# A change to a kernel

A Trainium2 kernel in raw Bass for eight cores. Each change is traced through the code before it is run; then its result is given, and at the end why.

## The inputs

From the reference program:

~~~python
D_MODEL = 1024
BATCH = 8
SEQ = 2048
DEPTH = 1
A_WIDTH = D_MODEL // 2
A_GROUPS = 8
A_GROUP_DIM = A_WIDTH // A_GROUPS
CHUNK = 128
B_WIDTH = D_MODEL // 2
HYENA_ORDER = 2
SHORT_CONV = 3
FILTER_EMB = 33
FILTER_HIDDEN = 64
N_DIRS = 2
DECAY_TARGET = 1e-2
FAST_DECAY_PCT = 0.3
SLOW_DECAY_PCT = 1.5
DECAY_SHIFT = 0.05
N_BRANCHES = 2
D_FF = 4 * D_MODEL
EPS = 1e-6
IN_COLS = 2 * A_WIDTH + (HYENA_ORDER + 1) * B_WIDTH + N_BRANCHES * D_MODEL
def setup_inputs(seed: int = 0) -> dict:
    key = jax.random.key(seed)
    ks = jax.random.split(key, 32)
    nrm = lambda k, s, sc: jax.random.normal(k, s, jnp.float32) * sc
    gain = lambda k, s: 1.0 + 0.02 * jax.random.normal(k, s, jnp.float32)
    Dp = DEPTH
    return {
        "x": nrm(ks[0], (BATCH, SEQ, D_MODEL), 1.0),
        "g_pre_mix": gain(ks[1], (Dp, D_MODEL)),
        "w_in": nrm(ks[2], (Dp, D_MODEL, IN_COLS), D_MODEL ** -0.5),
        "a_v_gain": gain(ks[3], (Dp, A_WIDTH)),
        "a_w_s": nrm(ks[4], (Dp, A_GROUPS, CHUNK, CHUNK), CHUNK ** -0.5),
        "a_b_s": gain(ks[5], (Dp, A_GROUPS, CHUNK)),
        "w_out_a": nrm(ks[6], (Dp, A_WIDTH, D_MODEL), A_WIDTH ** -0.5),
        "b_conv_w": nrm(ks[7], (Dp, SHORT_CONV, (HYENA_ORDER + 1) * B_WIDTH), SHORT_CONV ** -0.5),
        "b_conv_b": nrm(ks[8], (Dp, (HYENA_ORDER + 1) * B_WIDTH), 0.02),
        "b_filt_w1": nrm(ks[9], (Dp, FILTER_EMB, FILTER_HIDDEN), FILTER_EMB ** -0.5),
        "b_filt_b1": nrm(ks[10], (Dp, FILTER_HIDDEN), 0.02),
        "b_filt_f1": gain(ks[11], (Dp, FILTER_HIDDEN)),
        "b_filt_w2": nrm(ks[12], (Dp, FILTER_HIDDEN, FILTER_HIDDEN), FILTER_HIDDEN ** -0.5),
        "b_filt_b2": nrm(ks[13], (Dp, FILTER_HIDDEN), 0.02),
        "b_filt_f2": gain(ks[14], (Dp, FILTER_HIDDEN)),
        "b_filt_w3": nrm(ks[15], (Dp, FILTER_HIDDEN, HYENA_ORDER * N_DIRS * B_WIDTH), FILTER_HIDDEN ** -0.5),
        "b_skip": nrm(ks[16], (Dp, HYENA_ORDER, B_WIDTH), 1.0),
        "w_out_b": nrm(ks[17], (Dp, B_WIDTH, D_MODEL), B_WIDTH ** -0.5),
        "w_o": nrm(ks[18], (Dp, D_MODEL, D_MODEL), D_MODEL ** -0.5),
        "g_post_mix": gain(ks[19], (Dp, D_MODEL)),
        "g_pre_ffn": gain(ks[20], (Dp, D_MODEL)),
        "w_ff1": nrm(ks[21], (Dp, D_MODEL, D_FF), D_MODEL ** -0.5),
        "w_ff2": nrm(ks[22], (Dp, D_FF, D_MODEL), D_FF ** -0.5),
        "g_post_ffn": gain(ks[23], (Dp, D_MODEL)),
    }
~~~

## The kernel

This version passes the check below. Parts that the changes do not touch are left out, as marked.

~~~python
import math
from contextlib import ExitStack
import numpy as np
import ml_dtypes
import concourse.bass as bass
import concourse.mybir as mybir
from concourse.bass_utils import run_bass_kernel_spmd
F32 = mybir.dt.float32
BF16 = mybir.dt.bfloat16
AF = mybir.ActivationFunctionType
ALU = mybir.AluOpType
L = 2048
# ... lines 13 to 15 left out
KB = 1024
# ... lines 17 to 20 left out
S_SS1, S_MV, S_BN, S_PW, S_M, S_H, S_F, S_FB1, S_FB2, S_F16 = 0, 32, 64, 76, 80, 96, 112, 128, 129, 130
# ... lines 22 to 36 left out
def build_program():
# ... lines 38 to 57 left out
    sel_d = dt_in("sel", [34, 2, 128], BF16)
    tabS_d = dt_in("tabS", [128, 7, 128], BF16)
    FT_d = dt_in("FT", [128, 32, 256], BF16)
# ... lines 61 to 73 left out
    with ExitStack() as es:
        ARENA = 204 * KB
        AR = es.enter_context(nc.sbuf_tensor("arena", [128, ARENA // 2], BF16))
        PS = es.enter_context(nc.psum_tensor("ps", [128, 8, 512], F32))
# ... lines 78 to 80 left out
        stats = es.enter_context(nc.sbuf_tensor("stats", [128, 136], F32))
# ... lines 82 to 86 left out
        def view(off, shape, dtype):
            esz = 4 if dtype == F32 else 2
            n = math.prod(shape[1:])
            assert off % 4 == 0 and off + n * esz <= ARENA
            ap = AR[0:shape[0], off // 2: off // 2 + n * esz // 2]
            if dtype != BF16:
                ap = ap.bitcast(dtype)
            if len(shape) == 3:
                ap = ap.rearrange("p (a b) -> p a b", a=shape[1])
            elif len(shape) == 4:
                ap = ap.rearrange("p (a b c) -> p a b c", a=shape[1], b=shape[2])
            return ap
# ... lines 99 to 101 left out
        def sem(name):
            return es.enter_context(nc.semaphore(name))
        def sems(name, n):
            return [sem("%s%d" % (name, b)) for b in range(n)]
        psb = lambda b: PS[:, b, :]
        pspair = lambda s: PS[:, 2 * s:2 * s + 2, :].rearrange("p a b -> p (a b)")
        psp = lambda b: PS[:, b:b + 2, :].rearrange("p a b -> p (a b)")
        psT = lambda b, k: PS[:, b, :].bitcast(BF16)[:, 0:k * 128].rearrange("p (k t) -> p k t", k=k)
        stc = lambda c: stats[:, c:c + 1]
        cpc = lambda c: colp[:, c:c + 1]
        xnT = view(0, [128, 8, L], BF16)
        FT = view(32 * KB, [128, 32, 256], BF16)
# ... lines 114 to 134 left out
        fb = [stats[:, S_FB1:S_FB1 + 1], stats[:, S_FB2:S_FB2 + 1]]
        fc = [colp[:, C_F1:C_F1 + 1], stats[:, S_F16:S_F16 + 1]]
        hr = ring(48, 4, [128, 2, 2 * 512], BF16)
        sqr = ring(160, 2, [128, 1024], BF16)
        fE = ring(84, 2, [128, 512], F32)
        fsum = [view(o * KB, [128, 512], F32) for o in (196, 200)]
        stA = ring(180, 3, [128, 1024], BF16)
        skipRow, sdRow, skP = ring(164, 3, [2, 512], F32)
        skipHL = view(198 * KB, [34, 512], BF16)
        sel = view(202 * KB, [34, 2, 128], BF16)
        HY_COL = [2048, 1024, 1536]
        hwb = [view(o * KB, [128, 8, 512], BF16) for o in (112, 120, 112)]
        hpc = ring(128, 3, [128, 1024], F32)
        hob = ring(140, 2, [128, L], BF16)
        z_tok = view(96 * KB, [128, NT, 512], BF16)
        x1_tok = view(80 * KB, [128, NT, 512], BF16)
        x2_tok = view(96 * KB, [128, NT, 512], BF16)
        HY_DST = [z_tok, x1_tok, x2_tok]
        Az = ring(148, 4, [128, 2, 512], BF16)
        Ak = ring(156, 4, [128, 2, 512], BF16)
        KS = ring(164, 2, [128, 2, 512], F32)
        Pr = ring(172, 2, [128, 2, 512], BF16)
# ... lines 157 to 162 stand in the diff
        bsel = view(203 * KB, [104, 512], BF16)
        y_aT = view(112 * KB, [128, 4, L], BF16)
        wbU = view(64 * KB, [128, 8, 512], BF16)
        wbV = view(72 * KB, [128, 8, 512], BF16)
        guv = ring(128, 3, [128, 1024], F32)
        wsT = view(200 * KB, [128, 8, 128], BF16)
        vnb = ring(140, 4, [128, 512], BF16)
        ya = ring(144, 3, [128, 512], BF16)
        mergedT = view(148 * KB, [128, 8, L], BF16)
        woa, wob = ring(80, 2, [128, 4, D], BF16)
        wg = ring(180, 2, [128, 8, 2, 128], BF16)
        sga = ring(64, 2, [128, 512], F32)
        sgb = ring(68, 2, [128, 512], F32)
        m1 = ring(72, 2, [128, 512], F32)
        m2 = ring(76, 2, [128, 512], F32)
        wo = view(128 * KB, [128, 8, D], BF16)
        GpmRow = view(144 * KB, [128, D], F32)
        rowP2 = view(188 * KB, [128, 2048], F32)
        GpreRow, GpfRow = rowP2[:, 0:1024], rowP2[:, 1024:2048]
        wff2 = view(0, [128, 32, D], BF16)
        fT = view(64 * KB, [128, 32, 512], BF16)
        w1b = [view(o * KB, [128, 8, 256], BF16) for o in (196, 200, 184)]
        hnT = mergedT
        tmp = ring(112, 4, [128, D], F32)
        hsb = ring(180, 2, [128, D], BF16)
        hv = [view((96 + 4 * i if i < 4 else 4 * i - 16) * KB, [128, D], F32) for i in range(NT)]
        consts, small_ld, norm_ld, filt_ld = sem("consts"), sem("small_ld"), sem("norm_ld"), sem("filt_ld")
        skip_ld, tab_ld, w3_ld = map(sem, ("skip_ld", "tab_ld", "w3_ld"))
        xt_ld = sems("xt_ld", 8)
        s1_sq, s1_xs, s1_tr, s1_cp = map(sem, ("s1_sq", "s1_xs", "s1_tr", "s1_cp"))
        n_sd, n_rs = sem("n_sd"), sem("n_rs")
        f_wa, f_wm, f_wp, f_p1, f_p2, f_a, f_sin, f_e, f_q, f_hs = map(
            sem, ("f_wa", "f_wm", "f_wp", "f_p1", "f_p2", "f_a", "f_sin", "f_e", "f_q", "f_hs"))
        f_hp, f_E, f_h, f_sq, f_ss, f_nm, f_A, f_Ae, f_sd, f_nr, f_sk, f_nc, f_cs = map(
            sem, ("f_hp", "f_E", "f_h", "f_sq", "f_ss", "f_nm", "f_A", "f_Ae", "f_sd", "f_nr", "f_sk", "f_nc", "f_cs"))
        stA_st = sems("stA_st", 3)
        hy_wb = sems("hy_wb", 3)
        hy_ed, hy_ee, hy_p, hy_pc, hy_e, hy_w, hy_o, hy_ob, hy_t, hy_cp = map(
            sem, ("hy_ed", "hy_ee", "hy_p", "hy_pc", "hy_e", "hy_w", "hy_o", "hy_ob", "hy_t", "hy_cp"))
        st_p, st_e = sem("st_p"), sem("st_e")
# ... lines 203 to 212 stand in the diff
            sem, ("g_ya", "g_yb", "g_pa", "g_pb", "g_sa", "g_sb", "g_m1", "g_m2", "g_m"))
        wff1_cv, wff2_cv = sem("wff1_cv"), sem("wff2_cv")
        wff2_ld = sems("wff2_ld", 4)
        w1b_ld = sems("w1b_ld", 3)
        hv_ld = sems("hv_ld", 4)
        m_p, m_sq, p_sd, p_rs, m_tmp, m_h, h_sq, h_sd, h_rs, h_sb, h_t, h_cp = map(
            sem, ("m_p", "m_sq", "p_sd", "p_rs", "m_tmp", "m_h", "h_sq", "h_sd", "h_rs", "h_sb", "h_t", "h_cp"))
        f1_p, f1_r, f1_f, f2_p, o_tmp, o_w = map(
            sem, ("f1_p", "f1_r", "f1_f", "f2_p", "o_tmp", "o_w"))
        out_st, h_st = sems("out_st", 4), sems("h_st", 6)
        def wait_past(e, s, n):
            if n > 0:
                e.wait_ge(s, n)
        def wait_stores(e, ring_sems, n):
            for b in range(len(ring_sems)):
                wait_past(e, ring_sems[b], 16 * ring_count(n, b, len(ring_sems)))
        def sync_program(sp):
            def store_A(a, dst):
                sp.dma_start(out=dst, in_=stA[a % 3]).then_inc(stA_st[a % 3], 16)
            def load_Ak(o, q):
                m = 16 * o + q
                wait_past(sp, lp_k, 2 * (m - 3))
                sp.dma_start(out=Ak[m % 4], in_=rows_of(Dk[o], q)).then_inc(Ak_ld[m % 4], 16)
# ... lines 236 to 263 left out
            for i in range(NT):
                wait_past(sp, xt_ld[i % 8], 16 * (i // 8))
                sp.dma_start(out=xt[i], in_=x[i * 128:(i + 1) * 128, :]).then_inc(xt_ld[i % 8], 16)
                if i == 3:
# ... lines 268 to 270 left out
                    sp.dma_start(out=sel, in_=sel_d).then_inc(norm_ld, 16)
# ... lines 272 to 316 left out
            sp.wait_ge(a_t, NT)
# ... lines 318 to 374 left out
        def gpsimd_program(pl):
            def projection(g):
                for hf in range(2):
                    c0 = HY_COL[g] + hf * 256
                    pl.dma_start(out=hwb[g][:, :, hf * 256:(hf + 1) * 256], in_=w_in_v[:, :, c0:c0 + 256]
                                 ).then_inc(hy_wb[g], 16)
            def convert_ff1(n0, n1):
                for fp in range(n0, n1):
                    pl.dma_start(out=wff1s_d[fp].rearrange("p (k c) -> p k c", k=8),
                                 in_=w_ff1_v[:, :, fp * 256:(fp + 1) * 256]).then_inc(wff1_cv, 16)
            def load_ff2(c):
                pl.dma_start(out=wff2[:, c * 4:(c + 1) * 4, :], in_=w_ff2_v[:, c * 4:(c + 1) * 4, :]
                             ).then_inc(wff2_ld[c // 2], 16)
            def convert_ff2(c):
                pl.dma_start(out=wff2s_d[c].rearrange("p (k c) -> p k c", k=4),
                             in_=w_ff2_v[:, c * 4:(c + 1) * 4, :]).then_inc(wff2_cv, 16)
            def load_wg(j):
                for ab in range(2):
                    c0 = 2560 + ab * 1024 + j * 128
                    pl.dma_start(out=wg[j % 2][:, :, ab, :], in_=w_in_v[:, :, c0:c0 + 128]).then_inc(wg_ld[j % 2], 16)
            def gate_root(j):
# ... lines 396 to 403 stand in the diff
            for o in range(2):
                pl.memset(fsum[o], 0.0).then_inc(f_ss, 1)
            for w in range(32):
                pl.wait_ge(f_sq, w + 1)
                for d in range(2):
                    pl.wait_ge(f_ss, 2 * w + d + 2 if w or d else 2)
                    pl.tensor_tensor(out=fsum[w % 2], in0=fsum[w % 2], in1=sqr[w % 2][:, d * 512:(d + 1) * 512], op=ALU.add
                                     ).then_inc(f_ss, 1)
                if w == 9:
                    pl.wait_ge(s1_xs, 4)
                    projection(0)
                if w == 11:
                    projection(1)
                if w == 14:
                    pl.wait_ge(s1_xs, 8)
                    pl.dma_start(out=FT, in_=FT_d).then_inc(tab_ld, 16)
                if w >= 17 and w % 3 == 2:
                    convert_ff1(w // 3 - 5, w // 3 - 4)
            pl.wait_ge(f_nm, 1)
            pl.dma_start(out=wsT, in_=wsT_d).then_inc(gate_ld, 16)
            pl.wait_ge(f_A, 32)
            pl.wait_ge(f_sq, 32)
            pl.dma_start(out=IT, in_=IT_d).then_inc(tab_ld, 16)
            pl.wait_ge(hy_p, 8)
            projection(2)
            pl.wait_ge(st_p, 4)
            pl.wait_ge(s1_xs, NT)
            pl.dma_start(out=wbU, in_=w_in_v[:, :, 0:512]).then_inc(gate_ld, 16)
            pl.wait_ge(st_p, 8)
            convert_ff1(5, 6)
            pl.wait_ge(st_p, 14)
            convert_ff1(6, 7)
            pl.wait_ge(lp_b, 2)
            pl.dma_start(out=wbV, in_=w_in_v[:, :, 512:1024]).then_inc(gate_ld, 16)
            for n in range(3):
                pl.wait_ge(lp_b, 10 + 8 * n)
                convert_ff1(7 + n, 8 + n)
# ... lines 441 to 447 stand in the diff
            pl.dma_start(out=woa, in_=w_out_a.rearrange("(k p) c -> p k c", p=128)).then_inc(wout_ld, 16)
            gate_root(2)
            pl.wait_ge(lp_b, 40)
            convert_ff1(12, 13)
            gate_root(3)
            pl.wait_ge(lp_b, 46)
            pl.dma_start(out=wob, in_=w_out_b.rearrange("(k p) c -> p k c", p=128)).then_inc(wout_ld, 16)
            wait_stores(pl, stA_st, 64)
            gate_root(4)
            pl.wait_ge(lp_b, 52)
            convert_ff1(13, 14)
            pl.wait_ge(lp_b, 58)
            load_wg(0)
            convert_ff1(14, 15)
            for j in range(5, 8):
                gate_root(j)
            pl.wait_ge(iv_p, 29)
            load_wg(1)
            pl.wait_ge(a_y, NT)
            pl.wait_ge(a_vnb, NT)
# ... lines 468 to 478 left out
        def tensor_program(pe):
# ... lines 480 to 485 left out
            def hidden_layer(layer, g):
                for t in range(2):
# ... lines 488 to 491 left out
                    else:
                        pe.wait_ge(f_q, ch + 1)
                        pe.matmul(psb(2 * ch + 1), fw2, fs1[ch], start=True, stop=True).then_inc(f_p2, 1)
            def hidden_layers():
                pe.wait_ge(small_ld, 80)
                pe.wait_ge(consts, 6)
                for k in range(4):
                    hidden_layer(k // 2, k % 2)
            def filter_products(w):
# ... lines 501 to 504 left out
                for d in range(2):
                    wc = slice(o * 1024 + d * 512, o * 1024 + d * 512 + 512)
                    wait_past(pe, f_h, 2 * (w - 1) + d + 1 if w else 0)
                    pe.matmul(psb(d), HM[:, cols], WH[:, wc], start=True, stop=False)
                    pe.matmul(psb(d), HM[:, cols], WM[:, wc], start=False, stop=False)
                    pe.matmul(psb(d), HL[:, cols], WL[:, wc], start=False, stop=True).then_inc(f_hp, 1)
# ... lines 511 to 515 left out
            def filter_step_one(a):
# ... lines 517 to 522 left out
                pe.matmul(psb(2), tabS[:, T_C, :], hf, start=True, stop=False)
                pe.matmul(psb(2), tabS[:, c2, :], hb, start=False, stop=True)
                pe.matmul(psb(3), tabS[:, T_SN, :], hf, start=True, stop=False)
                pe.matmul(psb(3), tabS[:, s2, :], hb, start=False, stop=True).then_inc(f_A, 1)
# ... lines 527 to 532 left out
            def step_one(k, rhs):
                wait_past(pe, st_e, k)
                pe.matmul(psb(2), tabS[:, T_C, :], rhs, start=True, stop=True)
                pe.matmul(psb(3), tabS[:, T_SN, :], rhs, start=True, stop=True).then_inc(st_p, 1)
# ... lines 537 to 586 left out
                        hy_edges(0)
                    if w == 35:
                        filter_norm()
                    if w in T_AT:
                        hy_trans(T_AT.index(w))
                norm_columns()
            def second_projection():
                hy_half(8, 0)
                hy_half(8, 1)
                hy_trans(6)
                hy_trans(7)
                hy_edges(1)
                for u in range(9, 18):
                    for half in range(2):
                        k = 2 * (u - 9) + half
                        hy_half(u, half)
                        if k < 16:
                            step_one(k, z_tok[:, k, :])
                    if u >= 10:
# ... lines 606 to 617 stand in the diff
                pe.matmul(psb(2 + n % 2), FT[:, g, 64:192], Az[m % 4][:, ab, :], start=True, stop=True).then_inc(lp_z, 1)
            def loop_inverse(o, g):
                n = 32 * o + g
                pe.wait_ge(lp_m, n + 1)
                if o == 0:
                    wait_past(pe, lp_ea, g)
                elif g >= 1:
                    if g % 2 == 1:
                        pe.wait_ge(lp_ea, 32 + (g - 1) // 2 + 1)
                    else:
                        pe.wait_ge(lp_eb, (g - 1) // 2 + 1)
                pe.matmul(psb(4), IT[:, g, 0, :], Pr[n % 2][:, 0, :], start=True, stop=False)
                pe.matmul(psb(4), IT[:, g, 1, :], Pr[n % 2][:, 1, :], start=False, stop=True).then_inc(lp_b, 1)
            def first_loop_and_third_projection():
                pe.wait_ge(tab_ld, 32)
# ... lines 633 to 638 stand in the diff
                    if g < 32:
                        loop_products(0, g)
                    if g < 24 and g % 4 < 2:
                        hy_half(18 + g // 4, g % 4)
                    if g % 8 in (0, 2) and g < 32:
                        hy_trans(16 + 2 * (g // 8) + g % 8 // 2)
            def inverse_step_two(m):
                pe.wait_ge(Bld_ld[m % 4], 16 * (m // 4 + 1))
                wait_past(pe, iv_w, m - 1)
                pe.matmul(psb(m % 2), tabS[:, 5, :], Bld[m % 4][:, 0, :], start=True, stop=False)
                pe.matmul(psb(m % 2), tabS[:, 6, :], Bld[m % 4][:, 1, :], start=False, stop=True).then_inc(iv_p, 1)
            def gate_in(i, part):
                if i == 0 and part == 0:
                    pe.wait_ge(gate_ld, 48)
                    pe.wait_ge(hy_cp, 24)
                if part == 0:
                    wait_past(pe, a_gv, i)
                for k in range(4 * part, 4 * part + 4):
                    pe.matmul(psb(5), xnT[:, k, i * 128:(i + 1) * 128], wbU[:, k, :], start=(k == 0), stop=(k == 7))
                    m = pe.matmul(psb(6), xnT[:, k, i * 128:(i + 1) * 128], wbV[:, k, :], start=(k == 0), stop=(k == 7))
                if part == 1:
                    m.then_inc(a_p, 1)
            def gate_mix(i):
# ... lines 662 to 668 stand in the diff
                                  start=False, stop=(g == 7))
                m.then_inc(a_sp, 1)
            def gate_trans(i):
                pe.wait_ge(a_y, i + 1)
                for cb in range(4):
                    t = pe.transpose(psT(7, 4)[:, cb, :], ya[i % 3][:, cb * 128:(cb + 1) * 128], ident[:])
                t.then_inc(a_t, 1)
            def gate_slot(t):
                j, s = t // 8, t % 8
                if s in (0, 1, 4, 5) and j < 8:
                    gate_in(2 * j + s // 4, s % 4)
                if s == 2 and 1 <= j < 9:
                    gate_mix(2 * j - 2)
                elif s == 4 and 1 <= j < 9:
                    gate_trans(2 * j - 2)
                elif s == 6 and 1 <= j < 9:
                    gate_mix(2 * j - 1)
                elif s == 0 and 2 <= j:
                    gate_trans(2 * j - 3)
            def first_result():
                pe.wait_ge(lp_ea, 32)
                for t in range(4):
                    gate_slot(t)
                for n2 in range(18):
                    if n2 < 16:
                        inverse_step_two(n2)
                    if n2 >= 2:
                        pe.wait_ge(iv_w, n2 - 1)
                        step_one(16 + n2 - 2, ur[n2 % 2])
                    if n2 < 14:
# ... lines 699 to 704 stand in the diff
                    if g < 32:
                        loop_products(1, g)
                    gate_slot(18 + g)
            def second_result():
                pe.wait_ge(lp_eb, 16)
                for t in range(52, 56):
                    gate_slot(t)
                for n2 in range(18):
                    if n2 < 16:
                        inverse_step_two(16 + n2)
                    gate_slot(56 + n2)
                    if 2 <= n2 < 18:
                        j = n2 - 2
                        pe.wait_ge(iv_w, 16 + j + 1)
                        wait_past(pe, zo_cp, j // 2 - 1)
                        for cb in range(4):
                            t = pe.transpose(psT(2 + j // 2 % 2, 8)[:, 4 * (j % 2) + cb, :],
                                             ur[j % 2][:, cb * 128:(cb + 1) * 128], ident[:])
                        t.then_inc(zo_t, 1)
            def merge():
                pe.wait_ge(wout_ld, 32)
                pe.wait_ge(a_cp, NT)
                pe.wait_ge(zo_cp, 8)
                for it in range(32):
# ... lines 729 to 731 left out
                    for cb in range(4):
                        m = pe.matmul(psb(b0), woa[:, cb, j * 128:(j + 1) * 128], y_aT[:, cb, t0:t0 + 512],
                                      start=(cb == 0), stop=(cb == 3))
                    m.then_inc(g_ya, 1)
                    for cb in range(4):
                        m = pe.matmul(psb(b0 + 1), wob[:, cb, j * 128:(j + 1) * 128], zoT[:, cb, t0:t0 + 512],
# ... lines 738 to 741 left out
                    for k in range(8):
                        m = pe.matmul(psb(b0 + 2), wg[j % 2][:, k, 0, :], xnT[:, k, t0:t0 + 512], start=(k == 0),
                                      stop=(k == 7))
                    m.then_inc(g_pa, 1)
                    for k in range(8):
                        m = pe.matmul(psb(b0 + 3), wg[j % 2][:, k, 1, :], xnT[:, k, t0:t0 + 512], start=(k == 0),
                                      stop=(k == 7))
                    m.then_inc(g_pb, 1)
            def merged_out(i):
# ... lines 751 to 754 left out
                for half in range(2):
                    for k in range(8):
                        m = pe.matmul(psb(2 * out_pair(i) + half), mergedT[:, k, i * 128:(i + 1) * 128],
# ... lines 758 to 765 left out
            def ff1_unit(tb, f):
# ... lines 767 to 775 left out
                for k in range(8):
                    m = pe.matmul(psb(ff1_bank(tb, f)), w1b[n % 3][:, k, (f % 2) * 128:(f % 2) * 128 + 128],
                                  hnT[:, k, tb * 512:(tb + 1) * 512], start=(k == 0), stop=(k == 7))
                m.then_inc(f1_p, 1)
            def ff2(i):
# ... lines 781 to 784 left out
                for half in range(2):
                    for f in range(32):
# ... lines 787 to 790 left out
                        m = pe.matmul(psb(2 * s + half), fT[:, f, q * 128:(q + 1) * 128],
# ... lines 792 to 815 left out
        def scalar_program(ac):
# ... lines 817 to 832 left out
            def filter_weights():
                ac.wait_ge(f_wp, 1)
                ac.copy(out=WM, in_=w3).then_inc(f_wm, 1)
# ... lines 836 to 839 left out
            def x_root(b):
                ac.wait_ge(s1_sq, 8 * b + 8)
                eight = stats[:, S_SS1 + 8 * b:S_SS1 + 8 * b + 8]
# ... lines 843 to 856 left out
            def filter_evict(a):
                ac.wait_ge(f_A, a + 1)
                wait_past(ac, stA_st[a % 3], 16 * (a // 3))
                ac.copy(out=stA[a % 3], in_=psp(2)).then_inc(f_Ae, 1)
            def step_one(k):
# ... lines 862 to 864 left out
                ac.copy(out=stA[a % 3], in_=psp(2)).then_inc(st_e, 1)
            def hy_edges(g):
                ac.wait_ge(hy_ed, g + 1)
                wait_past(ac, hy_ob, 8 * g - 8)
                ac.copy(out=edgeS[:, g % 2, :], in_=PS[:, 7, 0:8]).then_inc(hy_ee, 1)
            def hy_unit(u):
# ... lines 871 to 875 left out
                act(hpc[u % 3], psp(hy_bank(u)), AF.Identity, w1c, cbc).then_inc(hy_pc, 1)
            def hy_copy(n):
                g, cb, half = n // 8, n % 8 // 2, n % 2
                ac.wait_ge(hy_t, n + 1)
                ac.copy(out=HY_DST[g][:, half * 8:(half + 1) * 8, cb * 128:(cb + 1) * 128], in_=psT(7, 8)
# ... lines 881 to 903 left out
                    if w - 1 in T_AT:
                        hy_copy(T_AT.index(w - 1))
            def second_projection():
                hy_copy(6)
                hy_copy(7)
                hy_edges(1)
                ac.wait_ge(f_cs, 8)
                hy_unit(8)
                for u in range(9, 18):
                    if u < 17:
                        step_one(2 * u - 18)
                    hy_unit(u)
                    if u < 17:
                        step_one(2 * u - 17)
                    if u >= 10:
                        hy_copy(u - 2)
                    if u == 16:
                        hy_edges(2)
            def loop_evict_k(o, g):
# ... lines 923 to 929 stand in the diff
                ac.wait_ge(lp_b, n + 1)
                wait_past(ac, Bst_st[m % 4], 16 * (m // 4))
                ac.copy(out=Bst[m % 4][:, n % 2, :], in_=psb(4)).then_inc(lp_ea, 1)
            def first_loop_and_third_projection():
                for g in range(34):
                    if g >= 2:
                        loop_evict_b(0, g - 2)
                    if g < 32:
                        loop_evict_k(0, g)
                    if g < 24 and g % 4 == 2:
                        hy_unit(18 + g // 4)
                    if g % 8 in (1, 3) and g < 32:
                        hy_copy(16 + 2 * (g // 8) + g % 8 // 2)
            def gate_in(i):
                ac.wait_ge(a_p, i + 1)
                wait_past(ac, a_y, i - 2)
                act(guv[i % 3], psp(5), AF.Gelu_apprx_tanh).then_inc(a_gv, 1)
            def gate_copy(i):
                ac.wait_ge(a_t, i + 1)
                ac.copy(out=y_aT[:, :, i * 128:(i + 1) * 128], in_=psT(7, 4)).then_inc(a_cp, 1)
# ... lines 950 to 972 left out
            def second_result():
# ... lines 974 to 976 left out
                for n2 in range(20):
                    gate_slot(56 + n2)
                    if 4 <= n2 < 20 and n2 % 2 == 0:
                        j = (n2 - 4) // 2
                        ac.wait_ge(zo_t, 2 * j + 2)
                        ac.copy(out=zoT4[:, :, :, 2 * j:2 * j + 2],
                                in_=psT(2 + j % 2, 8).rearrange("p (r c) n -> p c n r", r=2)).then_inc(zo_cp, 1)
            def merge():
                for it in range(32):
# ... lines 986 to 988 left out
                    act(sga[bb], psb(b0 + 2), AF.Sigmoid).then_inc(g_sa, 1)
                    ac.wait_ge(g_pb, it + 1)
                    wait_past(ac, g_m2, it - 1)
                    act(sgb[bb], psb(b0 + 3), AF.Sigmoid).then_inc(g_sb, 1)
# ... lines 993 to 1005 left out
            def hn_copy(i):
                ac.wait_ge(h_t, i + 1)
                ac.copy(out=hnT[:, :, i * 128:(i + 1) * 128], in_=psT(6 + i % 2, 8)).then_inc(h_cp, 1)
            def ff1_unit(tb, f):
                n, bank = 32 * tb + f, psb(ff1_bank(tb, f))
# ... lines 1011 to 1023 left out
            ac.wait_ge(consts, 6)
# ... lines 1025 to 1048 left out
        def vector_program(ve):
            def tt(o, a, b, op):
                return ve.tensor_tensor(out=o, in0=a, in1=b, op=op)
            def stt(o, a, s, b, op0, op1):
                return ve.scalar_tensor_tensor(out=o, in0=a, scalar=s, in1=b, op0=op0, op1=op1)
            def ts(o, a, s1, s2, op0, op1):
                if s2 is None:
                    return ve.tensor_scalar(out=o, in0=a, scalar1=s1, scalar2=None, op0=op0)
                return ve.tensor_scalar(out=o, in0=a, scalar1=s1, scalar2=s2, op0=op0, op1=op1)
            def inverse_root(col, had, s):
                ve.wait_ge(*had)
                ve.reciprocal(out=col, in_=col).then_inc(s, 1)
            def biases():
                ve.wait_ge(small_ld, 80)
                ts(fc[1], cpc(C_F2), 16.0, None, ALU.mult, None).then_inc(consts, 1)
                for j in range(2):
                    tt(fb[j], cpc((C_F1, C_F2)[j]), cpc((C_B1, C_B2)[j]), ALU.mult).then_inc(consts, 1)
            def hidden_in(layer, g):
                rows = slice(0, 64 if layer == 0 else 128)
                for t in range(2):
# ... lines 1069 to 1075 stand in the diff
            def hidden_out(layer, g):
                rows = slice(0, 64 if layer == 0 else 128)
                for t in range(2):
                    ch = 2 * g + t
                    n = 4 * layer + ch
                    a, e, q = fa[ch][rows, :], fe[ch][rows, :], fq[ch][rows, :]
                    ve.wait_ge(f_sin, 4 * n + 4)
                    stt(e, e, 0.5, q, ALU.subtract, ALU.mult).then_inc(f_e, 1)
                    ve.wait_ge(f_e, n + 1)
                    dst = fs1[ch] if layer == 0 else h2T[:, ch * 512:(ch + 1) * 512]
                    stt(dst, a, 0.5, e, ALU.subtract, ALU.mult).then_inc(f_q, 1)
            def filter_weights(part):
                if part == 0:
                    ve.wait_ge(w3_ld, 32)
                    ve.wait_ge(f_wa, 48)
                    tt(w3, w3, WH, ALU.subtract).then_inc(f_wp, 1)
                else:
                    ve.wait_ge(f_wm, 1)
                    tt(WL[0:64, :], w3[0:64, :], WM[0:64, :], ALU.subtract).then_inc(f_wp, 1)
            def hidden_split(g, part):
# ... lines 1096 to 1102 left out
                elif part == 2:
                    ve.wait_ge(f_hs, 5 * g + 1)
                    tt(rH[64:128, :], h2T[64:128, c], HL[64:128, c], ALU.subtract).then_inc(f_hs, 1)
# ... lines 1106 to 1108 left out
                else:
                    ve.wait_ge(f_hs, 5 * g + 4)
                    tt(HL[64:128, c], rH[64:128, :], HM[64:128, c], ALU.subtract).then_inc(f_hs, 1)
# ... lines 1112 to 1125 left out
            def x_scale(i):
                if i % 8 == 0:
                    eight = stats[:, S_SS1 + i:S_SS1 + i + 8]
# ... lines 1129 to 1135 left out
            def filter_scale(w):
# ... lines 1137 to 1141 left out
                for d in range(2):
                    ve.wait_ge(f_hp, 2 * w + d + 1)
                    stt(hr[s % 4][:, o, d * 512:(d + 1) * 512], fE[s % 2], 0.8, psb(d), ALU.add, ALU.mult
                        ).then_inc(f_h, 1)
            def norm_rows():
                ve.memset(skipHL, 0.0).then_inc(f_sk, 1)
                ve.wait_ge(f_sd, 1)
                ve.wait_ge(skip_ld, 16)
                tt(skP, skipRow, sdRow, ALU.mult).then_inc(f_nr, 1)
                ve.wait_ge(f_nr, 2)
                ve.wait_ge(f_sk, 1)
                ve.tensor_copy(out=skipHL[0:2, :], in_=skP).then_inc(f_sk, 1)
                ve.wait_ge(f_sk, 2)
                tt(skipHL[32:34, :], skP, skipHL[0:2, :], ALU.subtract).then_inc(f_sk, 1)
            def gate_bias():
                ve.memset(bsP, 0.0).then_inc(f_sk, 1)
                ve.wait_ge(filt_ld, 96)
                ve.wait_ge(f_sk, 4)
                n = 4
                for part, r in enumerate((0, 64, 96)):
                    rows = slice(r, r + 8)
                    for k in range(part + 1):
                        ve.tensor_copy(out=bsP[rows, :], in_=bsF[rows, :]).then_inc(f_sk, 1)
                        n += 1
                        if k < part:
                            ve.wait_ge(f_sk, n)
                            tt(bsF[rows, :], bsF[rows, :], bsP[rows, :], ALU.subtract).then_inc(f_sk, 1)
                            n += 1
                            ve.wait_ge(f_sk, n)
            def norm_columns():
# ... lines 1172 to 1174 left out
                for o in range(2):
                    for j, c in enumerate((C_W0, C_W1, C_W2, C_CB)):
                        tt(csc[:, o, j, :], colp[:, c + 4 * o:c + 4 * o + 4], nrc[:, o:8:2], ALU.mult
                           ).then_inc(f_cs, 1)
            def hy_unit(u, part=None):
# ... lines 1180 to 1183 left out
                p, pc = psp(hy_bank(u)), hpc[u % 3]
                ob = hob[(u // 2) % 2][:, half * 1024:(half + 1) * 1024]
                if part != 1:
                    ve.wait_ge(hy_pc, u + 1)
                    ve.wait_ge(hy_ee, g + 1)
                    if half == 1:
                        stt(pc[:, 0:1], edge[:, 0:1], w0c, pc[:, 0:1], ALU.mult, ALU.add).then_inc(hy_e, 1)
                    stt(pc[:, 1:1024], p[:, 0:1023], w0c, pc[:, 1:1024], ALU.mult, ALU.add).then_inc(hy_w, 1)
# ... lines 1192 to 1197 left out
                stt(ob[:, 0:1023], p[:, 1:1024], w2c, pc[:, 0:1023], ALU.mult, ALU.add).then_inc(hy_o, 1)
                if half == 0:
                    stt(ob[:, 1023:1024], edge[:, 1:2], w2c, pc[:, 1023:1024], ALU.mult, ALU.add).then_inc(hy_ob, 1)
                else:
                    ve.tensor_copy(out=ob[:, 1023:1024], in_=pc[:, 1023:1024]).then_inc(hy_ob, 1)
            def filters_and_first_projection():
                ve.wait_ge(norm_ld, 48)
                for w in range(STEPS):
                    if w < 32:
                        filter_scale(w)
                    if 1 <= w < 6:
                        hidden_split(1, w - 1)
                    if w in X_AT:
                        x_scale(X_AT.index(w))
                    if w - 2 in X_AT:
                        x_copy(X_AT.index(w - 2))
                    if w - 2 in U_AT:
                        hy_unit(U_AT.index(w - 2))
                norm_columns()
            def second_projection():
                ve.wait_ge(f_cs, 8)
                for u in range(8, 18):
                    hy_unit(u)
                    if u == 12:
# ... lines 1222 to 1229 stand in the diff
                z = PS[:, 2 + n % 2:3 + n % 2, :].broadcast_to([128, 2, 512])
                tt(Pr[n % 2], z, KS[n % 2], ALU.mult).then_inc(lp_m, 1)
            def loop_evict_b(o, g):
                n = 32 * o + g
                m = n // 2
                ve.wait_ge(lp_b, n + 1)
# ... lines 1236 to 1241 stand in the diff
                    if g < 24 and g % 4 >= 2:
                        hy_unit(18 + g // 4, g % 4 - 2)
            def gate_stats(i):
                bn = stats[:, S_BN + 6 * (i % 2):S_BN + 6 * (i % 2) + 6]
                ve.wait_ge(a_gv, i + 1)
                wait_past(ve, a_var, i - 1)
                ve.bn_stats(out=bn, in_=guv[i % 3][:, 512:1024]).then_inc(a_bn, 1)
                ve.wait_ge(a_bn, i + 1)
                ve.bn_aggr(out=stats[:, S_MV + 2 * i:S_MV + 2 * i + 2], in_=bn).then_inc(a_var, 1)
                if i % 2 == 1:
                    two = stats[:, S_MV + 2 * i - 1:S_MV + 2 * i + 2:2]
                    ve.wait_ge(a_var, i + 1)
                    ts(two, two, EPS, None, ALU.add, None).then_inc(n_sd, 1)
            def gate_in(i):
                v = guv[i % 3][:, 512:1024]
                ve.wait_ge(n_rs, i // 2 + 3)
                ts(v, v, stc(S_MV + 2 * i), stc(S_MV + 2 * i + 1), ALU.subtract, ALU.mult).then_inc(a_vn, 1)
                ve.wait_ge(a_vn, i + 1)
                wait_past(ve, a_sp, i - 3)
                tt(vnb[i % 4], v, gainRow, ALU.mult).then_inc(a_vnb, 1)
            def gate_out(i):
                ve.wait_ge(a_sp, i + 1)
                wait_past(ve, a_t, i - 2)
                tt(ya[i % 3], psb(7), guv[i % 3][:, 0:512], ALU.mult).then_inc(a_y, 1)
            def gate_slot(t):
                j, s = t // 8, t % 8
                if s in (3, 7) and j < 8:
                    gate_stats(2 * j + s // 4)
                if s == 0 and 1 <= j < 9:
                    gate_in(2 * j - 2)
                elif s == 1 and 1 <= j < 9:
                    gate_in(2 * j - 1)
                elif s in (3, 7) and 1 <= j < 9:
                    gate_out(2 * j - 2 + s // 4)
            def first_result():
                ve.wait_ge(hy_cp, 24)
                ve.wait_ge(skip_ld, 32)
                for t in range(4):
                    gate_slot(t)
                for n2 in range(16):
                    if n2 < 16:
                        ve.wait_ge(iv_p, n2 + 1)
                        wait_past(ve, st_p, 16 + n2 - 1 if n2 >= 2 else 0)
                        stt(ur[n2 % 2], psb(n2 % 2), 1.0 / 2048.0, x1_tok[:, n2, :], ALU.mult, ALU.mult).then_inc(iv_w, 1)
# ... lines 1286 to 1291 stand in the diff
                    if g < 32:
                        loop_product(1, g)
                    gate_slot(18 + g)
            def second_result():
                ve.wait_ge(st_p, 32)
                for t in range(52, 56):
                    gate_slot(t)
                for n2 in range(17):
                    if n2 < 16:
                        ve.wait_ge(iv_p, 16 + n2 + 1)
                        wait_past(ve, zo_t, n2 - 1)
                        stt(ur[n2 % 2], psb(n2 % 2), 1.0 / 2048.0, x2_tok[:, n2, :], ALU.mult, ALU.mult).then_inc(iv_w, 1)
                    gate_slot(56 + n2)
            def merge():
                for it in range(32):
                    j, tg, b0, bb = it // 4, it % 4, 4 * (it % 2), it % 2
                    ve.wait_ge(g_ya, it + 1)
                    ve.wait_ge(g_sa, it + 1)
                    wait_past(ve, g_m, it - 1)
                    tt(m1[bb], psb(b0), sga[bb], ALU.mult).then_inc(g_m1, 1)
                    ve.wait_ge(g_yb, it + 1)
                    ve.wait_ge(g_sb, it + 1)
                    tt(m2[bb], psb(b0 + 1), sgb[bb], ALU.mult).then_inc(g_m2, 1)
                    ve.wait_ge(g_m1, it + 1)
                    ve.wait_ge(g_m2, it + 1)
                    tt(mergedT[:, j, tg * 512:(tg + 1) * 512], m1[bb], m2[bb], ALU.add).then_inc(g_m, 1)
            def merged_norm(i):
# ... lines 1319 to 1329 left out
                tt(hv[i], hv[i], tmp[i % 4], ALU.add).then_inc(m_h, 1)
            def hn_norm(i):
                inverse_root(stc(S_H + i), (h_sd, i + 1), h_rs)
                ve.wait_ge(h_rs, i + 1)
                ve.wait_ge(m_h, i + 1)
                wait_past(ve, h_t, i - 1)
                stt(hsb[i % 2], hv[i], stc(S_H + i), GpreRow, ALU.mult, ALU.mult).then_inc(h_sb, 1)
            def ff2(i):
                inverse_root(stc(S_F + i), (p_sd, NT + i + 1), p_rs)
                ve.wait_ge(p_rs, NT + i + 1)
                ve.wait_ge(m_h, NT)
                wait_past(ve, out_st[i % 4], 16 * (i // 4))
                stt(tmp[i % 4], pspair(i % 2), stc(S_F + i), GpfRow, ALU.mult, ALU.mult).then_inc(o_tmp, 1)
                ve.wait_ge(o_tmp, i + 1)
                ve.wait_ge(hv_ld[i % 4], 16 * (2 + i // 4))
                tt(tmp[i % 4], tmp[i % 4], hv[i % 4], ALU.add).then_inc(o_w, 1)
            ve.memset(stats[:], 0.0).then_inc(consts, 1)
            ve.memset(epsT[:, 0:1], EPS).then_inc(consts, 1)
            ve.memset(epsT[:, 1:2], math.log(16.0)).then_inc(consts, 1)
            ve.memset(sel2[:], 0.0).then_inc(consts, 1)
# ... lines 1350 to 1356 stand in the diff
            first_loop_and_third_projection()
            first_result()
            second_loop()
            second_result()
            merge()
            for i in range(NT + 1):
                if i < NT:
                    merged_norm(i)
                if i >= 1:
                    hn_norm(i - 1)
            for i in range(NT):
                ff2(i)
        with nc.Block() as block:
            @block.sync
            def _(sp):
                sync_program(sp)
            @block.gpsimd
            def _(pl):
                gpsimd_program(pl)
# ... lines 1376 to 1386 left out
def _constants():
# ... lines 1388 to 1397 left out
    FT = np.zeros((4, 16, 2, 32, 4, 4, 16))
    IT = np.zeros((2, 4, 16, 32, 2, 4, 16, 2))
    for l in range(4):
        cl, sl = c[:, l].transpose(1, 0, 2), s[:, l].transpose(1, 0, 2)
        for half in range(2):
            FT[l, :, 0, :, half, l, :], FT[l, :, 1, :, half, l, :] = cl, sl
            FT[l, :, 0, :, 2 + half, l, :], FT[l, :, 1, :, 2 + half, l, :] = -sl, cl
# ... lines 1405 to 1409 left out
    _CONST["FT"] = np.ascontiguousarray(FT.reshape(128, 32, 256)).astype(bf)
    _CONST["IT"] = np.ascontiguousarray(IT.reshape(128, 32, 2, 128)).astype(bf)
    _CONST["ident"] = np.eye(128, dtype=np.float32).astype(bf)
    _CONST["sel"] = np.zeros((34, 2, 128), np.float32).astype(bf)
    for o in range(2):
        _CONST["sel"][[o, 32 + o], o, :] = 1.0
# ... lines 1416 to 1432 left out
def kernel(x, g_pre_mix, w_in, a_v_gain, a_w_s, a_b_s, w_out_a, b_conv_w, b_conv_b,
# ... lines 1434 to 1459 left out
    shared = {
# ... lines 1461 to 1465 left out
        "ident": c["ident"], "sel": c["sel"], "tabS": c["tabS"], "FT": c["FT"], "IT": c["IT"],
# ... lines 1467 to 1478 left out
~~~

## The check

Each version is built for the chip and then run in the instruction-level simulator with its race detector on. The run must end, and the outputs must be finite and agree with the reference within bounds. A version can fail by a data race, a semaphore race, a deadlock, NaN or inf, wrong values, a read of memory that it has not written, or a refusal by the build. The simulator fills memory that was never written with NaN and refuses most reads of bytes that still belong to an earlier tile.

## Change 1, to the kernel above

~~~diff
--- before.py
+++ after.py
@@ -157,6 +157,7 @@
         Bst = [view(o * KB, [128, 2, 512], BF16) for o in (176, 178, 190, 192)]
         Bld = ring(186, 4, [128, 2, 512], BF16)
         ur = ring(194, 2, [128, 512], BF16)
+        skB = view(194 * KB, [128, 512], F32)
         zoT = view(32 * KB, [128, 4, L], BF16)
         bsF = view(170 * KB, [104, 128], F32)
         bsP = view(202 * KB + 512, [104, 128], BF16)
@@ -203,10 +204,11 @@
         Az_ld, Ak_ld, Bst_st, Bld_ld = sems("Az_ld", 4), sems("Ak_ld", 4), sems("Bst_st", 4), sems("Bld_ld", 4)
         lp_k, lp_z, lp_ke, lp_m, lp_b = map(sem, ("lp_k", "lp_z", "lp_ke", "lp_m", "lp_b"))
         lp_ea, lp_eb = sem("lp_ea"), sem("lp_eb")
+        lp_kr = sem("lp_kr")
         iv_p, iv_w, zo_t, zo_cp = map(sem, ("iv_p", "iv_w", "zo_t", "zo_cp"))
         gate_ld = sem("gate_ld")
-        a_p, a_pw, a_gv, a_bn, a_var, a_vn, a_vnb, a_sp, a_y, a_t, a_cp = map(
-            sem, ("a_p", "a_pw", "a_gv", "a_bn", "a_var", "a_vn", "a_vnb", "a_sp", "a_y", "a_t", "a_cp"))
+        a_p, a_gv, a_bn, a_var, a_vn, a_vnb, a_sp, a_y, a_t, a_cp = map(
+            sem, ("a_p", "a_gv", "a_bn", "a_var", "a_vn", "a_vnb", "a_sp", "a_y", "a_t", "a_cp"))
         wout_ld, wo_ld, gains_ld = map(sem, ("wout_ld", "wo_ld", "gains_ld"))
         wg_ld = sems("wg_ld", 2)
         g_ya, g_yb, g_pa, g_pb, g_sa, g_sb, g_m1, g_m2, g_m = map(
@@ -396,8 +398,6 @@
                 two = stats[:, S_MV + 4 * j + 1:S_MV + 4 * j + 4:2]
                 pl.wait_ge(n_sd, j + 3)
                 pl.tensor_tensor(out=two, in0=two, in1=stats[:, S_PW:S_PW + 2], op=ALU.pow).then_inc(n_rs, 1)
-            pl.wait_ge(consts, 1)
-            pl.memset(stats[:, S_PW:S_PW + 2], -0.5).then_inc(a_pw, 1)
             pl.wait_ge(small_ld, 80)
             for w, lo in ((WH, 0), (WH, 64), (WL, 64)):
                 pl.dma_start(out=w[lo:lo + 64, :], in_=fw3_d).then_inc(f_wa, 16)
@@ -441,7 +441,7 @@
             for n in range(2):
                 pl.wait_ge(iv_w, 2 + 8 * n)
                 convert_ff1(10 + n, 11 + n)
-                pl.wait_ge(a_pw, 1)
+                pl.wait_ge(consts, 7)
                 gate_root(n)
             pl.wait_ge(iv_w, 16)
             pl.wait_ge(lp_b, 34)
@@ -606,12 +606,14 @@
                         hy_trans(u - 2)
                     if u == 16:
                         hy_edges(2)
+            def spread_skip(o):
+                pe.matmul(psb(4), sel[:, o, :], skipHL, start=True, stop=True).then_inc(f_sk, 1)
             def loop_products(o, g):
                 n, m, ab = 32 * o + g, 16 * o + g // 2, g % 2
                 pe.wait_ge(Ak_ld[m % 4], 16 * (m // 4 + 1))
+                wait_past(pe, lp_kr, n + o + 1)
+                pe.matmul(psb(0), FT[:, g, 0:128], Ak[m % 4][:, ab, :], start=True, stop=True)
                 wait_past(pe, lp_ke, n)
-                pe.matmul(psb(0), FT[:, g, 0:128], Ak[m % 4][:, ab, :], start=True, stop=False)
-                pe.matmul(psb(0), sel[:, o, :], skipHL, start=False, stop=True)
                 pe.matmul(psb(1), FT[:, g, 128:256], Ak[m % 4][:, ab, :], start=True, stop=True).then_inc(lp_k, 1)
                 pe.wait_ge(Az_ld[m % 4], 16 * (m // 4 + 1))
                 wait_past(pe, lp_m, n - 1)
@@ -633,6 +635,7 @@
                 pe.wait_ge(f_sk, 3)
                 pe.wait_ge(hy_ob, 18)
                 pe.wait_ge(st_e, 16)
+                spread_skip(0)
                 for g in range(34):
                     if g >= 2:
                         loop_inverse(0, g - 2)
@@ -662,7 +665,7 @@
                 pe.wait_ge(a_vnb, i + 1)
                 wait_past(pe, a_cp, i)
                 if i == 0:
-                    pe.wait_ge(f_sk, 13)
+                    pe.wait_ge(f_sk, 14)
                 pe.matmul(psb(7), bsP, bsel, start=True, stop=False)
                 for g in range(8):
                     m = pe.matmul(PS[:, 7, g * 64:(g + 1) * 64], wsT[:, g, :], vnb[i % 4][:, g * 64:(g + 1) * 64],
@@ -699,6 +702,7 @@
                         gate_slot(4 + n2)
             def second_loop():
                 pe.wait_ge(st_e, 32)
+                spread_skip(1)
                 for g in range(34):
                     if g >= 2:
                         loop_inverse(1, g - 2)
@@ -923,7 +927,7 @@
                 n = 32 * o + g
                 ac.wait_ge(lp_k, n + 1)
                 wait_past(ac, lp_m, n - 1)
-                ac.copy(out=KS[n % 2].rearrange("p a b -> p (a b)"), in_=psp(0)).then_inc(lp_ke, 1)
+                ac.copy(out=KS[n % 2][:, 1, :], in_=psb(1)).then_inc(lp_ke, 1)
             def loop_evict_b(o, g):
                 n = 32 * o + g
                 m = n // 2
@@ -1069,7 +1073,7 @@
                     ch = 2 * g + t
                     n = 4 * layer + ch
                     ve.wait_ge((f_p1, f_p2)[layer], ch + 1)
-                    ve.wait_ge(consts, 9)
+                    ve.wait_ge(consts, 10)
                     wait_past(ve, f_q, n - 3)
                     ts(fa[ch][rows, :], PS[rows, 2 * ch + layer, :], fc[layer][rows, :], fb[layer][rows, :],
                        ALU.mult, ALU.add).then_inc(f_a, 1)
@@ -1222,8 +1226,16 @@
                         norm_rows()
                     if u == 14:
                         gate_bias()
+            def copy_skip(o):
+                ve.wait_ge(f_sk, o + 14)
+                ve.tensor_copy(out=skB, in_=psb(4)).then_inc(lp_kr, 1)
+                ve.wait_ge(lp_kr, 33 * o + 1)
             def loop_product(o, g):
                 n = 32 * o + g
+                ve.wait_ge(lp_k, n + 1)
+                wait_past(ve, lp_m, n - 1)
+                tt(KS[n % 2][:, 0, :], psb(0), skB, ALU.add).then_inc(lp_kr, 1)
+                ve.wait_ge(lp_kr, n + o + 2)
                 ve.wait_ge(lp_ke, n + 1)
                 ve.wait_ge(lp_z, n + 1)
                 wait_past(ve, lp_b, n - 1)
@@ -1236,6 +1248,7 @@
                 wait_past(ve, Bst_st[m % 4], 16 * (m // 4))
                 ve.tensor_copy(out=Bst[m % 4][:, 1, :], in_=psb(4)).then_inc(lp_eb, 1)
             def first_loop_and_third_projection():
+                copy_skip(0)
                 for g in range(32):
                     if g < 32:
                         loop_product(0, g)
@@ -1286,6 +1299,7 @@
                     if n2 < 14:
                         gate_slot(4 + n2)
             def second_loop():
+                copy_skip(1)
                 for g in range(34):
                     if g >= 2 and g % 2 == 1:
                         loop_evict_b(1, g - 2)
@@ -1350,7 +1364,8 @@
             ve.wait_ge(consts, 4)
             ve.memset(sel2[:, 0, 0:1], 1.0).then_inc(consts, 1)
             ve.memset(sel2[:, 1, 1:2], 1.0).then_inc(consts, 1)
-            ve.wait_ge(consts, 6)
+            ve.memset(stats[:, S_PW:S_PW + 2], -0.5).then_inc(consts, 1)
+            ve.wait_ge(consts, 7)
             hidden_layers()
             filters_and_first_projection()
             second_projection()
~~~

### Trace

**Step 1. The diff, hunk by hunk.**
- New `skB`: [128,512] F32 at 194 KB, 2 KB long.
- New semaphore `lp_kr`; `a_pw` is dropped.
- Pool loses `wait_ge(consts, 1)` and its memset of `stats[:, S_PW:S_PW+2]`. The wait before `gate_root` becomes `consts` 7.
- PE gains `spread_skip(o)`, which writes bank 4 and increments `f_sk`. `loop_products` drops the `sel` matmul on bank 0 and waits on `lp_kr` there and on `lp_ke` for bank 1.
- `spread_skip(0)` and `spread_skip(1)` are called before the loops. `gate_mix` waits for `f_sk` 14 instead of 13.
- ACT copies only bank 1, into `KS[n % 2][:, 1, :]`.
- `hidden_in` waits for `consts` 10 instead of 9.
- DVE gains `copy_skip(o)`, called before each loop, and `loop_product` gains an add of bank 0 and `skB`.
- DVE memsets `S_PW` with a `consts` increment, then waits for 7.

**Step 2. `consts`.** DVE increments are: `stats` 1, `epsT` 2 and 3, `sel2` 4, a wait for 4, two `sel2` writes 5 and 6, the new memset 7, a wait for 7. `biases` then adds three (`fc[1]` and two `fb`), which gives 10, as `hidden_in` now asks. The new memset overwrites columns 76–77 of a tensor cleared by increment 1, and the wait for 4 orders the two. PE and ACT still wait for 6. Could the seventh increment stand in for the sixth? All are DVE instructions and the Trainium skill's TensorE page calls VectorE a strict FIFO, so 6 is met by the `sel2` writes. Columns 76–77 lie between `S_BN` (64–75) and `S_M` (80), so no stats column is hit. Pool reads `S_PW` only after `wait_ge(consts, 7)` in the printed lines. Removing Pool's wait for 1 exposes `pl.memset(fsum[o])`, which is in the arena, not in `stats`.

**Step 3. `f_sk`, now incremented by two engines.** `norm_rows` gives 1, 2, 3. `gate_bias` gives 4 for the memset; part 0 gives 5; part 1 gives 6, 7, 8; part 2 gives 9 to 13. `spread_skip(0)` makes 14 and `spread_skip(1)` makes 15. `copy_skip` waits for `o + 14`: 14 and 15. Could PE's increment arrive among those of `gate_bias` and satisfy its inner waits early? PE first waits for `hy_ob` 18, which comes from unit 17 on DVE, whereas `gate_bias` runs after unit 12–14 on that same FIFO. So 13 is reached before PE adds one. `gate_mix(0)` runs in slot 10, in `first_result`; 14 is then the total and covers `bsP`. Increment 15 comes later on PE itself, and only after DVE has passed its wait for 14, because PE needed `lp_kr`.

**Step 4. Bank 4.** Before `spread_skip(0)`, PE waits for `hy_ob` 18 and `st_e` 16. Any projection unit up to 17 that used the bank has been read by ACT (`hy_pc`) and by DVE. The `hy_bank` lines are left out, but the passing loop already owns bank 4 while units 18 to 23 run. The next writer is `loop_inverse(0, 0)`, which waits for `lp_m` 1; DVE gives that after `copy_skip(0)` and its `wait_ge(lp_kr, 1)`. For o = 1: PE waited for `lp_ea` 32 at `first_result`, so ACT has drained the bank; `first_result` uses banks 0–3 and 5–7. `loop_inverse(1, 0)` waits for `lp_m` 33, after `copy_skip(1)`. No reader and writer share the bank.

**Step 5. `lp_kr` counts.** `copy_skip(0)` makes 1, and product (0,g) makes g + 2.
- n = 0: PE waits for 1; DVE waits for 2 after its add.
- n = 16: PE waits for 17, which is product 15's add; DVE waits for 18.
- n = 31: PE waits for 32; DVE reaches 33.
- `copy_skip(1)` makes 34 and waits for 33 + 1.
- n = 32: PE waits for 32 + 1 + 1 = 34; DVE's add makes 35 = 32 + 1 + 2.
- n = 63: PE waits for 65; DVE reaches 66.

Every value agrees.

**Step 6. Banks 0 and 1 and `KS`.** DVE reads bank 0 after `lp_k` n+1, attached to the later bank 1 matmul; matmuls complete in program order. PE rewrites bank 0 only after that add, and bank 1 only after `lp_ke` n. ACT on bank 1 and DVE on bank 0 are different banks. `KS[n%2]` is reused after `lp_m` n−1 on both writers, in disjoint halves. The product reads it after waits on `lp_kr` and `lp_ke`, so the same-engine read-after-write hazard has its semaphore. Into `first_result`: PE's `lp_ea` 32 follows `lp_b` 32, hence `lp_m` 32, hence both evictions. Into the second loop: `iv_w` 16, waited for by `step_one(31)`, covers DVE's reads of banks 0 and 1.

**Step 7. `skB` lies exactly on `ur`.** `ur` is two 1 KB slots at 194 and 195 KB, and `skB` covers both. Does `copy_skip(1)` overwrite `ur` while PE reads it? `spread_skip(1)` follows `wait_ge(st_e, 32)`, which follows all 32 `st_p`, so the last `ur` read has finished, and `copy_skip(1)` waits for `f_sk` 15. In the other direction, the first `ur` write in `first_result` and in `second_result` is on DVE after product 31 or 63, whose `skB` read was awaited through `lp_kr`. `Bld` ends at 194 and `fsum` begins at 196. `rowP2` covers 188–196, but its load is not printed; it must already follow the last `ur` use in `second_result`, later than `skB`. What else held 194–196 KB before the first loop is in lines left out.

**Step 8. Operands and values.** The add takes one PSUM and one SBUF input, both fp32, starting at partition 0, so the PSUM page's one-PSUM-input limit holds. The `sel` matmul is [34,128] by [34,512], one bank, with `start=True`. Rows o and 32+o of `sel` are one in every column, so all partitions get high plus low part, the same term that bank 0 accumulated before. `skipHL` and `sel` had to survive into loop 1 already.

**Step 9. Deadlock.** PE's new need at trip g is the first add of product g−1, so DVE must have passed whatever follows product g−2.
- First loop, g = 4: DVE must pass `hy_unit(18, 0)` after product 2. That needs ACT's unit at its trip 2 and PE's halves from trips 0 and 1, all earlier.
- g = 8: product 7 is needed before `hy_trans(18)`; unit 19 follows it on DVE, and ACT made its part at trip 6.
- Second loop, g = 9: PE needs DVE's slot 18+7, whose PE parts were issued by trip 7. `gate_root(3)`, needed in slot 32 (g = 14), waits for `lp_b` 40, reached at PE trip 9.
- g = 30: slot 48 needs `gate_root(5)`, after `lp_b` 58, reached at trip 27.
- DVE's odd `loop_evict_b(1, g-2)` waits on an inverse that PE issues before that trip's products.

`copy_skip(0)` and `copy_skip(1)` wait on PE instructions that ask nothing later of DVE. No cycle appears.

**Step 10. Weighing.** No fault was found in the printed lines. The riskiest access is `copy_skip(1)` writing `skB` over `ur`, closed by `pe.wait_ge(st_e, 32)` before `spread_skip(1)` together with `ve.wait_ge(f_sk, o + 14)`. The remaining doubt is an unseen tenant of 194–196 KB or an unseen wait on `consts`. The forecast is that the version passes.

Verdict before the run: it passes the check (chance of passing: 88 in 100).

### Result

The version passed the check.

## Why change 1 passed

A near version failed with a data race:

~~~text
PsumBankConflict: PSUM bank conflict (core 0): PE WRITE(ps) and the earlier DVE READ(ps) both use PSUM bank 4, partitions 0-31, and nothing orders them: the earlier instruction is DVE instruction #231 and engine PE is only synchronized with DVE instructions through #230.
Prior Instruction I-10228 : DVE TensorCopy out=[dt.float32@arena_set+49664:[[52224, 128], [1, 512]]] in=[dt.float32@ps_set+2048:[[4096, 128], [1, 512]]]  update:S[lp_kr]++1
[cut]
~~~

From that version to this one:

~~~diff
--- before.py
+++ after.py
@@ -666,5 +666,5 @@
                 wait_past(pe, a_cp, i)
                 if i == 0:
-                    pe.wait_ge(f_sk, 13)
+                    pe.wait_ge(f_sk, 14)
                 pe.matmul(psb(7), bsP, bsel, start=True, stop=False)
                 for g in range(8):
@@ -1228,5 +1228,5 @@
                         gate_bias()
             def copy_skip(o):
-                ve.wait_ge(f_sk, o + 4)
+                ve.wait_ge(f_sk, o + 14)
                 ve.tensor_copy(out=skB, in_=psb(4)).then_inc(lp_kr, 1)
                 ve.wait_ge(lp_kr, 33 * o + 1)
~~~

The place most easily broken is the hand-over of PSUM bank 4 in `copy_skip`. DVE must not read it until PE's `spread_skip` matmul has landed. That matmul shares `f_sk` with DVE's own `norm_rows` and `gate_bias`, which raise it to 3 and then 13. So PE's first increment is 14 and its second 15, exactly `ve.wait_ge(f_sk, o + 14)`. PE raises the count only after `pe.wait_ge(hy_ob, 18)`, behind `gate_bias` on DVE.

The near version waited for `o + 4`, that is 4 and 5, which DVE's own `bsP` memset and first copy meet. Nothing then made `copy_skip` follow PE's matmul. The message names this pair's DVE side: a `TensorCopy` from `ps_set+2048` (4 banks of 512 floats) to `arena_set+49664` (194 KB, `skB`), with `lp_kr` incremented. PE is ordered only through DVE instruction #230, and the copy is #231. The cut text does not print the PE instruction, but `spread_skip(0)` fits: its wait for `hy_ob` 18 is met by the DVE instruction directly before `copy_skip(0)`, as #230 stands before #231.

The rule comes from the message and the PSUM page: two engines on one bank and quadrant need an ordering. The other differing wait, 13 to 14 in `gate_mix`, is not needed for this fault: `hy_ob` 18 already puts PE behind all 13 DVE increments.

The trace in hindsight. The forecast was right. Step 3 decided it: its recount of `f_sk` to 13, with 14 and 15 left for PE, is the count the near version got wrong, and step 4 tied it to bank 4. Step 10 ranked the overwrite of `ur` first, whereas the failure shown by a run was the bank 4 read at o = 0; the same wait closes both. One line of step 9 is imprecise: at g = 8 it says that unit 19 follows product 7 on DVE, but `hy_unit(19, 0)` runs at DVE's trip 6, before product 7, and only `hy_unit(19, 1)` follows it. ACT's part at trip 6 serves both, so the conclusion stands. No other false step was found. Step 4 rested on left-out `hy_bank` lines, and step 7 on an unprinted load of `rowP2` and unseen tenants of 194–196 KB. The pass settles those doubts for the simulator only; a chip run is not run.

To carry over. When a change makes a second engine increment a semaphore that the waiting engine also increments itself, count every earlier increment. Check that the waited value can be reached only with the other engine's one.
